# A change to a kernel

A Trainium2 kernel in Tile for eight cores. Each change is traced through the code before it is run; then its result is given, and at the end why.

## The inputs

From the reference program:

~~~python
D_MODEL = 2048
BATCH = 1
SEQ = 256
DEPTH = 2
GRID_W = 64
MLA_HEADS = 8
Q_LORA = 512
KV_LORA = 512
QK_NOPE = 128
QK_ROPE = 64
V_HEAD = 128
ROPE_THETA = 10000.0
Q_BLOCK = 128
NA_HEADS = 8
NA_HEAD_DIM = 128
NA_KH = 8
NA_KW = 16
D_FF = 4 * D_MODEL
EPS = 1e-6
MLA_W = MLA_HEADS * V_HEAD
NA_W = NA_HEADS * NA_HEAD_DIM
IN_WIDTHS = (Q_LORA, KV_LORA, QK_ROPE, NA_W, NA_W, NA_W, D_MODEL, D_MODEL)
IN_SPLITS = tuple(int(v) for v in np.cumsum(IN_WIDTHS)[:-1])
IN_TOTAL = int(sum(IN_WIDTHS))
kernel_name = "hybrid_mla_natten_sqrelu_encoder"
_drawn_inputs = setup_float32
def setup_float32(seed: int = 0) -> dict:
    key = jax.random.key(0)
    ks = jax.random.split(key, 16)
    f32 = jnp.float32
    def w(k, shape, fan_in):
        return jax.random.normal(k, shape, f32) * fan_in ** -0.5
    def gain(k, shape):
        return 1.0 + 0.01 * jax.random.normal(k, shape, f32)
    return {
        "x": jax.random.normal(ks[0], (BATCH, SEQ, D_MODEL), f32),
        "norm_mix": gain(ks[1], (DEPTH, D_MODEL)),
        "w_in": w(ks[2], (DEPTH, D_MODEL, IN_TOTAL), D_MODEL),
        "norm_qa": gain(ks[3], (DEPTH, Q_LORA)),
        "w_uq": w(ks[4], (DEPTH, Q_LORA, MLA_HEADS * (QK_NOPE + QK_ROPE)), Q_LORA),
        "norm_kva": gain(ks[5], (DEPTH, KV_LORA)),
        "w_ukv": w(ks[6], (DEPTH, KV_LORA, MLA_HEADS * (QK_NOPE + V_HEAD)), KV_LORA),
        "rpb": 0.02 * jax.random.normal(ks[7], (DEPTH, NA_HEADS, 2 * NA_KH - 1, 2 * NA_KW - 1), f32),
        "w_o_mla": w(ks[8], (DEPTH, MLA_W, D_MODEL), MLA_W),
        "w_o_na": w(ks[9], (DEPTH, NA_W, D_MODEL), NA_W),
        "w_out": w(ks[10], (DEPTH, D_MODEL, D_MODEL), D_MODEL),
        "norm_mlp": gain(ks[11], (DEPTH, D_MODEL)),
        "w_ff1": w(ks[12], (DEPTH, D_MODEL, D_FF), D_MODEL),
        "w_ff2": w(ks[13], (DEPTH, D_FF, D_MODEL), D_FF),
        "norm_final": gain(ks[14], (D_MODEL,)),
    }
def setup_float32(seed=0):
    import zlib
    import numpy as np
    out = dict(_drawn_inputs(seed))
    spreads = {}
    factors = {'norm_mix': 8.0,
     'norm_qa': 8.0,
     'norm_kva': 8.0,
     'rpb': 8.0,
     'norm_mlp': 4.886,
     'norm_final': 5.589}
    for name, (base, spread) in spreads.items():
        noise = np.random.default_rng([zlib.crc32(name.encode()), seed]).standard_normal(out[name].shape)
        drawn = base * np.exp(spread * noise) if base else spread * noise
        out[name] = __import__('jax').numpy.asarray(drawn.astype(out[name].dtype))
    for name, factor in factors.items():
        out[name] = (out[name] * factor).astype(out[name].dtype)
    return out
def setup_inputs():
    return {k: jnp.asarray(v).astype(jnp.bfloat16) for k, v in setup_float32(0).items()}
~~~

## The kernel

This version passes the check below. Parts that the changes do not touch are left out, as marked.

~~~python
import numpy as np
import concourse.bass as bass
from concourse import mybir
BF = mybir.dt.bfloat16
HF = mybir.dt.float16
FP = mybir.dt.float32
ALU = mybir.AluOpType
AF = mybir.ActivationFunctionType
AX = mybir.AxisListType
SYNC = (mybir.DependencyClass.Sync, mybir.DependencyReason.SCHED_ONLY)
ALL = ("core_a", "core_b", "hbm")
GROUPS = [list(range(8))]
EPS = 1e-6
D = 2048
S = 256
DEPTH = 2
# ... lines 17 to 28 left out
def _tables():
# ... lines 30 to 33 left out
    tq = np.concatenate([cos, cos, -sin, sin], axis=1).T
    nat = np.concatenate([cos, sin], axis=1).reshape(2, 128, 64).transpose(1, 0, 2)
# ... lines 36 to 58 left out
def _body(nc, tc, ins, out, cst, wp, ap, tp, pa, pb):
    def acc(shape=(128, 512), dt=FP):
        return pa.tile(list(shape), dt, name="acc", tag="acc")
    def sml(shape=(128, 512), dt=FP):
        return pb.tile(list(shape), dt, name="sml", tag="sml")
    def tmp(shape, dt, name, bufs=1):
        return tp.tile(list(shape), dt, name=name, tag=name, bufs=bufs)
    E = mybir.EngineType
# ... lines 67 to 79 stand in the diff
    growa = cst.tile([32, 128], BF, name="growa")
    growb = cst.tile([48, 128], BF, name="growb")
    nc.scalar.dma_start(out=growa[:], in_=ins["norm_mix"].rearrange("l (k p) -> (l k) p", p=128))
    nc.gpsimd.dma_start(out=growb[0:32], in_=ins["norm_mlp"].rearrange("l (k p) -> (l k) p", p=128))
    for l in range(DEPTH):
        nc.gpsimd.dma_start(out=growb[32 + 8 * l:36 + 8 * l], in_=ins["norm_qa"][l, :].rearrange("(k p) -> k p", p=128))
        nc.gpsimd.dma_start(out=growb[36 + 8 * l:40 + 8 * l], in_=ins["norm_kva"][l, :].rearrange("(k p) -> k p", p=128))
    tq = ctab[:, 0:256]
    rnat = ctab[:, 256:384].rearrange("p (t f) -> p t f", t=2)
    maskt = ctab[:, 384:448]
    idf = ctab[:, 448:576]
    idh = cst.tile([128, 128], HF, name="idh")
    idb = cst.tile([128, 128], BF, name="idb")
    jb = cst.tile([128, 128], BF, name="jb")
    onesf = cst.tile([128, 128], FP, name="onesf")
    nc.vector.memset(onesf[:], 1.0)
    mh = cst.tile([128, 4], FP, name="mh")
# ... lines 97 to 107 left out
    def load_in(l, names):
        win = ins["w_in"][l].rearrange("(k p) n -> p k n", p=128)
        for nm in names:
            base, n = wcols[nm]
            wide = 136 if nm == "v" else n
            t = wp.tile([128, 16, wide], BF, name="wi_" + nm, tag="wi_" + nm)
            pieces = 4
            for i in range(pieces):
                ks = slice(i * 16 // pieces, (i + 1) * 16 // pieces)
                wdma(t[:, ks, 0:n], win[:, ks, bass.ds(pid * n + base, n)])
            if nm == "v":
                wdma(t[:, :, 128:136], win[:, :, bass.ds(pid * 8 + 1024, 8)])
            W[l][nm] = t
    def load_up(l):
        w = W[l]
        uq = wp.tile([128, 4, 256], BF, name="uq", tag="uq")
# ... lines 124 to 126 left out
        w["ukv"] = wp.tile([128, 4, 256], BF, name="ukv", tag="ukv")
        wdma(w["ukv"][:], ins["w_ukv"][l].rearrange("(k p) n -> p k n", p=128))
    def load_o(l):
        w = W[l]
        to = wp.tile([128, 16, 256], BF, name="ff", tag="ff", bufs=8)
        w["w_o_na"], w["w_o_mla"] = to[:, 0:8], to[:, 8:16]
        w["w_out"] = wp.tile([128, 16, 256], BF, name="ff", tag="ff", bufs=8)
        for nm, k in (("w_o_na", 8), ("w_o_mla", 8), ("w_out", 16)):
            s = ins[nm][l].rearrange("(k p) n -> p k n", p=128)
            for i in range(k // 4):
                wdma(w[nm][:, 4 * i:4 * i + 4], s[:, 4 * i:4 * i + 4])
    def load_ff1(l, q):
        s = ins["w_ff1"][l].rearrange("(k p) n -> p k n", p=128)
        t = wp.tile([128, 16, 256], BF, name="ff", tag="ff", bufs=8)
        for i in range(4):
            wdma(t[:, 4 * i:4 * i + 4], s[:, 4 * i:4 * i + 4, q * 256:(q + 1) * 256])
        W[l].setdefault("ff1", []).append(t)
    def load_ff2(l, q):
        s = ins["w_ff2"][l].rearrange("(j p) n -> p j n", p=128)
        t = wp.tile([128, 8, 512], BF, name="ff", tag="ff", bufs=8)
# ... lines 147 to 161 stand in the diff
        for qy in range(4):
            base = (l * 15 + 7 - qy) * 127
            v = skew[base:base + 4 * 127]
            src = bass.AP(tensor=v.tensor, offset=v.offset, ap=[[1, 64], [127, 4], [1, 64]])
            nc.sync.dma_start(out=bias[64 * (qy % 2):64 * (qy % 2) + 64, l, qy // 2], in_=src)
# ... lines 167 to 172 stand in the diff
    load_ff2(0, 0)
    load_ff2(0, 1)
    gain = cst.tile([128, 80], FP, name="gain")
    def gain_T(rows, n, o):
        p = sml((128, 1024), BF)
        nc.tensor.transpose(p[:, 0:n], rows[:], idb[0:n, 0:n])
        nc.vector.tensor_copy(out=gain[:, o:o + n], in_=p[:, 0:n])
    gain_T(growa, 32, 0)
    gmix = lambda l, c: own[:, 2 * l + c:2 * l + c + 1]
    gmlp = lambda l, c: own[:, 4 + 2 * l + c:5 + 2 * l + c]
    gc = lambda l: own[:, 8 + l:9 + l]
# ... lines 184 to 196 stand in the diff
        nc.scalar.activation(out=sq[:, 0:n * 128], in_=src, func=AF.Square)
        def fin():
            p = sml()
            for i in range(n):
                mm(p[:, 0:1], sq[:, i * 128:(i + 1) * 128], onesf[:, 0:1], start=(i == 0), stop=(i == n - 1))
            nc.vector.tensor_copy(out=dst, in_=p[:, 0:1])
        return fin
    def send(cc, dst, src, sem):
        inc = cc.remote_dma_broadcast_einops(dst, src, remote_sem=cc.sems[sem], repeat="R p f -> S p R f")
# ... lines 206 to 249 stand in the diff
        nc.vector.tensor_copy(out=own[:, 2 * l:2 * l + 2], in_=gain[:, bass.ds(vpid * 2 + 16 * l, 2)])
# ... lines 251 to 263 stand in the diff
                ap.tile([128, 8, 256], HF, name="oen", tag="oen"), ap.tile([128, 2, 8, 128], HF, name="oem", tag="oem"))
    for l in range(DEPTH):
        w = W[l]
        last = l == DEPTH - 1
        def proj(p, wt, o, h):
            u = uk(h)
            for k in range(16):
                mm(p, wt[:, k, o:o + 128], u[:, k], start=(k == 0), stop=(k == 15))
        qa = tmp([128, 2, 128], HF, "na0")
        ka = tmp([128, 2, 128], HF, "na1")
        vn = tmp([128, 2, 128], HF, "vn")
        c2 = [tmp([128, 9], FP, f"c2{h}") for h in H]
        kpe = tmp([128, 2, 128], HF, "kpe")
        th = [[tmp([128, 2, 128], HF, f"th{g}{h}") for h in H] for g in "ab"]
        if l == 0:
            ce, c2e, oen, oem = mix_tiles()
            block = tc.collective(replica_groups=GROUPS, shared_outs=[ce[:], c2e[:], oen[:], oem[:]], sems=7)
            cc = block.__enter__()
        def lat(h, cc):
# ... lines 283 to 285 left out
            nc.vector.tensor_scalar(out=cp[:], in0=ps[:, 0:128], scalar1=gc(l), scalar2=None, op0=ALU.mult)
            send(cc, ce[:, h], cp[:], 2 * h)
            return sumsq_T(ps[:, 0:128], 1, c2[h][:, 0:1])
        held = {}
        def na_qk(nm, h, first=None):
            if first is not False:
                ps = acc()
                proj(ps[:, 0:128], w[nm], 0, h)
                held[nm, h] = ps
            if first is True:
# ... lines 296 to 341 stand in the diff
            sc = [1.0 if scales is None else scales[t] for t in H]
            for t in H:
                nc.vector.reduce_max(out=st[t][:, 0:1], in_=pS[t][:, 0:256], axis=AX.X)
                nc.vector.tensor_scalar(out=st[t][:, 1:2], in0=st[t][:, 0:1], scalar1=sc[t], scalar2=-1.0, op0=ALU.mult, op1=ALU.mult)
                nc.scalar.activation(out=P[t][:], in_=pS[t][:, 0:256], func=AF.Exp, bias=st[t][:, 1:2], scale=sc[t], accum_out=st[t][:, 2:3])
            for t in H:
                nc.vector.reciprocal(out=st[t][:, 3:4], in_=st[t][:, 2:3])
                nc.vector.tensor_scalar(out=P[t][:], in0=P[t][:], scalar1=st[t][:, 3:4], scalar2=None, op0=ALU.mult)
            return P
        def tp_(P, t):
            PT = tmp([128, 2, 128], HF, f"PT{t}")
            pt = sml((128, 1024), HF)
            for b in range(2):
                nc.tensor.transpose(pt[:, b * 128:(b + 1) * 128], P[:, b * 128:(b + 1) * 128], idh[:])
            if t == 0:
                nc.scalar.copy(out=PT[:].rearrange("p b t -> p (b t)"), in_=pt[:, 0:256])
            else:
                nc.vector.tensor_copy(out=PT[:].rearrange("p b t -> p (b t)"), in_=pt[:, 0:256])
# ... lines 360 to 394 stand in the diff
            na_qk("q", 0, False)
            na_qk("k", 0, False)
            f0()
            fin_b = res_b()
            na_v(0)
            gate(0, 0, 0)
            fin_b()
# ... lines 402 to 474 stand in the diff
            mm(p[:, 0:256], qpT[:, t], kpe[:].rearrange("p a b -> p (a b)"), start=True, stop=False)
            mm(p[:, 0:256], qnT[:, t], knT[:].rearrange("p a b -> p (a b)"), start=False, stop=True)
            pS.append(p)
        Pm = soft(pS, scq)
        gate(0, 1, 0)
        gate(0, 1, 1)
# ... lines 481 to 492 stand in the diff
        se = ap.tile([128, 2, 8, 1], FP, name="se", tag="se")
        hs = [tmp([128, 8, 128], HF, f"hs{h}") for h in H]
        yr = [ap.tile([128, 8, 256], HF, name=f"yr{h}", tag=f"yr{h}") for h in H]
        def y_na(h):
            t2 = tmp([128, 2, 128], FP, f"t2{h}")
            ps = acc()
            for c in range(2):
                for j in range(8):
                    mm(ps[:, c * 128:(c + 1) * 128], w["w_o_na"][:, j, c * 128:(c + 1) * 128], oen[:, j, h * 128:(h + 1) * 128],
# ... lines 502 to 517 left out
        def w_out(h, cc):
# ... lines 519 to 524 left out
            xg = tmp([128, 2, 128], HF, f"xg{h}")
            sx = tmp([128, 1], FP, f"sx{h}")
            nc.vector.scalar_tensor_tensor(out=xT[:, h], in0=ps[:, 0:256].rearrange("p (c t) -> p c t", c=2), scalar=0.5, in1=xT[:, h],
                                           op0=ALU.mult, op1=ALU.add)
            for c in range(2):
                nc.vector.scalar_tensor_tensor(out=xg[:, c], in0=xT[:, h, c], scalar=gmlp(l, c), in1=rin[h], op0=ALU.mult, op1=ALU.mult)
            send(cc, xe[:, h].rearrange("p r c t -> p r (c t)"), xg[:].rearrange("p c t -> p (c t)"), 2 + h)
            fin = sumsq_T(xT[:, h].rearrange("p c t -> p (c t)"), 2, sx[:])
            def done():
# ... lines 534 to 540 stand in the diff
                ps = acc()
                for j2 in range(2):
                    for r in range(8):
                        for ci in range(2):
                            mm(ps[:, j2 * 128:(j2 + 1) * 128], w["ff1"][jj][:, 2 * r + ci, j2 * 128:(j2 + 1) * 128], xe[:, h, r, ci],
                               start=(r == 0 and ci == 0), stop=(r == 7 and ci == 1))
                zr = tmp([128, 256], FP, "zr", bufs=2)
                nc.scalar.activation(out=zr[:], in_=ps[:, 0:256], func=AF.Relu, scale=0.25)
                nc.vector.tensor_tensor(out=hs[h][:, 2 * jj:2 * jj + 2].rearrange("p j t -> p (j t)"), in0=zr[:], in1=zr[:], op=ALU.mult)
# ... lines 550 to 565 left out
        def exchange(h, cc, sem):
            inc = cc.remote_dma_broadcast_einops(yr[h][:], ys[h][:], remote_sem=cc.sems[sem], rearrange="R P S F -> S P R F")
            cc.wait_inc(cc.sems[sem], inc, acquire=[yr[h][:]])
# ... lines 569 to 573 left out
        rm = [tmp([128, 1], FP, f"rm{h}") for h in H]
        rm2 = [tmp([128, 1], FP, f"rm2{h}") for h in H]
        ri = [tmp([128, 1], FP, f"ri{h}") for h in H]
        ys = [tmp([128, 8, 256], HF, f"ys{h}") for h in H]
        rf2 = [tmp([128, 128], FP, f"rf2{h}") for h in H] if not last else None
        rmb = [tmp([128, 128], FP, f"rmb{h}") for h in H] if not last else None
        xnat = ap.tile([128, 2, 256], FP, name="xnat", tag="xnat") if last else None
        with tc.collective(replica_groups=GROUPS, shared_outs=[me[:], xe[:], se[:]], sems=6) as cc:
            ta = y_na(0)
            y_mla(0, ta, cc)
            gate(1, 1, 1)
            tb = y_na(1)
            y_mla(1, tb, cc)
            load_ff2(l, 2)
            f0 = w_out(0, cc)
            f1 = w_out(1, cc)
            load_ff2(l, 3)
            if not last:
# ... lines 592 to 598 stand in the diff
                    rsqrt_mean(rm[h][:], rm[h][:], D)
                    nc.vector.tensor_tensor(out=rm2[h][:], in0=rm[h][:], in1=rinv[h], op=ALU.mult)
# ... lines 601 to 624 stand in the diff
            ce, c2e, oen, oem = mix_tiles()
# ... lines 626 to 644 stand in the diff
            def residual(h, l=l):
                ps = fold(h)
                y = tmp([128, 2, 128], FP, "y")
                us = tmp([128, 2, 128], HF, f"mg{h}")
                sx = tmp([128, 1], FP, f"sx{h}")
                nc.vector.tensor_tensor(out=y[:], in0=ps[:, 0:256].rearrange("p (c t) -> p c t", c=2),
                                        in1=rf2[h][:].unsqueeze(1).broadcast_to([128, 2, 128]), op=ALU.mult)
                nc.vector.tensor_tensor(out=xT[:, h], in0=y[:], in1=xT[:, h], op=ALU.add)
                for c in range(2):
                    nc.vector.scalar_tensor_tensor(out=us[:, c], in0=xT[:, h, c], scalar=gmix(l + 1, c), in1=rmb[h][:],
                                                   op0=ALU.mult, op1=ALU.mult)
                send(cc, ue[:, h].rearrange("p r c t -> p r (c t)"), us[:].rearrange("p c t -> p (c t)"), 7 + 2 * h)
                fin = sumsq_T(xT[:, h].rearrange("p c t -> p (c t)"), 2, sx[:])
                def done():
                    fin()
# ... lines 660 to 673 stand in the diff
            for q in range(2, 4):
                load_ff1(l + 1, q)
            load_ff2(l + 1, 0)
            load_ff2(l + 1, 1)
        else:
            gf = tmp([128, 256], BF, "gf")
            nc.gpsimd.dma_start(out=gf[:], in_=ins["norm_final"][bass.ds(gpid * 256, 256)].partition_broadcast(128))
            fe = ap.tile([128, 2, 8, 256], BF, name="fe", tag="ue")
# ... lines 682 to 687 stand in the diff
                    ps = fold(t)
                    nc.vector.scalar_tensor_tensor(out=xnat[:, t], in0=ps[:, 0:256], scalar=rm2[t][:], in1=xnat[:, t],
                                                   op0=ALU.mult, op1=ALU.add)
                    fs = tmp([128, 256], BF, f"fs{t}")
                    sf = tmp([128, 1], FP, f"sf{t}")
                    sq = tmp([128, 256], FP, "sq", bufs=2)
                    nc.scalar.activation(out=sq[:], in_=xnat[:, t], func=AF.Square, accum_out=sf[:])
# ... lines 695 to 703 stand in the diff
            for t in H:
                rf = tmp([128, 1], FP, f"rf{t}")
                total(rf[:], se[:, t])
                rsqrt_mean(rf[:], rf[:], D)
                fl = fe[:, t].rearrange("p r f -> p (r f)")
                nc.vector.tensor_scalar(out=fin[:, t, 0:1664], in0=fl[:, 0:1664], scalar1=rf[:], scalar2=None, op0=ALU.mult)
                nc.scalar.activation(out=fin[:, t, 1664:2048], in_=fl[:, 1664:2048], func=AF.Copy, scale=rf[:])
# ... lines 711 to 713 left out
~~~

## The check

Each version is built for the chip and then run in the instruction-level simulator with its race detector on. The run must end, and the outputs must be finite and agree with the reference within bounds. A version can fail by a data race, a semaphore race, a deadlock, NaN or inf, wrong values, a read of memory that it has not written, or a refusal by the build. The simulator fills memory that was never written with NaN and refuses most reads of bytes that still belong to an earlier tile. Tile gives a tile its slot at its first write; tiles of one tag take their slots in the order in which the code first writes them, while other ready work may be reordered; a deadlock over slots is found when the kernel is built.

## Change 1, to the kernel above

~~~diff
--- before.py
+++ after.py
@@ -67,13 +67,13 @@
     region = tc.manual_schedule(engines={E.PE, E.DVE, E.Activation, E.SP})
     region.__enter__()
     mm = nc.tensor.matmul
-    pid = nc.sync.partition_id()
-    gpid = nc.gpsimd.partition_id()
-    vpid = nc.vector.partition_id()
     xn = ap.tile([128, 2, D], BF, name="xn", tag="me")
     xin = ins["x"].rearrange("b (t p) d -> p (b t) d", p=128)
     for t in range(2):
         nc.sync.dma_start(out=xn[:, t], in_=xin[:, t])
+    pid = nc.sync.partition_id()
+    gpid = nc.gpsimd.partition_id()
+    vpid = nc.vector.partition_id()
     tabs = nc.inline_tensor(_tables(), name="tabs")
     ctab = cst.tile([128, 704], FP, name="ctab")
     nc.scalar.dma_start(out=ctab[:, 448:704], in_=tabs[:, 448:704])
@@ -147,15 +147,14 @@
         for i in range(4):
             wdma(t[:, 2 * i:2 * i + 2], s[:, 2 * i:2 * i + 2, q * 512:(q + 1) * 512])
         W[l].setdefault("ff2", []).append(t)
-    load_in(0, ["c"])
     v30 = tmp([30, 127], BF, "v30")
     nc.gpsimd.memset(v30[:], 0.0)
+    load_in(0, ["c"])
     nc.sync.dma_start(out=v30[:, 48:79], in_=ins["rpb"].rearrange("l h a b -> (l h a) b"))
-    xown = ap.tile([128, 2, 256], BF, name="xown", tag="xnat")
-    nc.sync.dma_start(out=xown[:], in_=xin[:, :, bass.ds(pid * 256, 256)])
     load_in(0, ["q"])
     skew = nc.dram_tensor("rpb_pad", [30 * 127], BF)
     nc.sync.dma_start(out=skew[:].rearrange("(q f) -> q f", q=30), in_=v30[:])
+    nc.sync.dma_start(out=ctab[:, 0:448], in_=tabs[:, 0:448])
     load_in(0, ["k"])
     bias = cst.tile([128, DEPTH, 2, 4, 64], BF, name="bias")
     for l in range(DEPTH):
@@ -167,6 +166,8 @@
     load_in(0, ["v"])
     load_up(0)
     load_in(0, ["ga", "gb"])
+    xown = ap.tile([128, 2, 256], BF, name="xown", tag="xnat")
+    nc.sync.dma_start(out=xown[:], in_=xin[:, :, bass.ds(pid * 256, 256)])
     load_o(0)
     for q in range(4):
         load_ff1(0, q)
@@ -184,13 +185,9 @@
     def rsqrt_mean(dst, src, n, fac=None):
         nc.vector.tensor_scalar(out=dst, in0=src, scalar1=1.0 / n if fac is None else fac, scalar2=EPS, op0=ALU.mult, op1=ALU.add)
         nc.gpsimd.tensor_tensor(out=dst, in0=dst, in1=mh[:, 0:dst.free_size()], op=ALU.pow)
-    def bcast_dg(nat):
-        dg = tmp([128, 128], FP, "dg", bufs=4)
-        nc.vector.tensor_scalar(out=dg[:], in0=idf, scalar1=nat, scalar2=None, op0=ALU.mult)
-        return dg
-    def bcast_mm(dg, dst):
+    def bcast_mm(nat, dst):
         p = sml()
-        mm(p[:, 0:128], onesf[:], dg[:], start=True, stop=True)
+        mm(p[:, 0:128], nat.broadcast_to([128, 128]), idf, start=True, stop=True)
         nc.scalar.copy(out=dst, in_=p[:, 0:128])
     def sumsq_T(src, n, dst):
         sq = tmp([128, 256], FP, "sq", bufs=2)
@@ -206,44 +203,28 @@
         cc.wait_inc(cc.sems[sem], inc, acquire=[dst])
     def total(dst, src):
         nc.vector.tensor_reduce(out=dst, in_=src.rearrange("p r o -> p (o r)"), axis=AX.X, op=ALU.add)
-    ue = ap.tile([128, 2, 8, 2, 128], HF, name="ue", tag="ue")
+    ue = ap.tile([128, 2, 8, 2, 128], BF, name="ue", tag="ue")
     uk = lambda h: ue[:, h].rearrange("p r c t -> p (r c) t")
-    xs = ap.tile([128, 2, D], HF, name="xs", tag="xe")
-    rn = [tmp([128, 1], FP, f"rn{t}") for t in range(2)]
+    rn = tmp([128, 2], FP, "rn")
+    ssx = tmp([128, 2, 2], FP, "ssx")
+    CS = 1408
     def sq_part(t):
-        ss = tmp([128, 2], FP, f"ss{t}")
-        junk = ap.tile([128, D], HF, name="junk", tag="ce")
-        CS = 1408
-        nc.scalar.activation(out=junk[:, 0:CS], in_=xn[:, t, 0:CS], func=AF.Square, accum_out=ss[:, 0:1])
+        junk = ap.tile([128, D], HF, name="junk", tag="xe")
+        nc.scalar.activation(out=junk[:, 0:CS], in_=xn[:, t, 0:CS], func=AF.Square, accum_out=ssx[:, t, 0:1])
         nc.vector.scalar_tensor_tensor(out=junk[:, CS:D], in0=xn[:, t, CS:D], scalar=1.0, in1=xn[:, t, CS:D],
-                                       op0=ALU.mult, op1=ALU.mult, accum_out=ss[:, 1:2])
-        return ss
-    def rs_part(t, ss):
-        nc.vector.tensor_tensor(out=rn[t][:], in0=ss[:, 0:1], in1=ss[:, 1:2], op=ALU.add)
-        rsqrt_mean(rn[t][:], rn[t][:], D)
-    def xs_part(t):
-        for b in range(2):
-            nc.vector.tensor_scalar(out=xs[:, t, b * 1024:(b + 1) * 1024], in0=xn[:, t, b * 1024:(b + 1) * 1024],
-                                    scalar1=rn[t][:], scalar2=None, op0=ALU.mult)
+                                       op0=ALU.mult, op1=ALU.mult, accum_out=ssx[:, t, 1:2])
     def t_part(t, b):
-        p = acc((128, 8, 128), HF)
+        p = acc((128, 8, 128), BF)
         for k in range(8):
-            nc.tensor.transpose(p[:, k], xs[:, t, (8 * b + k) * 128:(8 * b + k + 1) * 128], idh[:])
-        nd = 8 if b == 0 else 2
+            nc.tensor.transpose(p[:, k], xn[:, t, (8 * b + k) * 128:(8 * b + k + 1) * 128], idb[:])
+        nd = 8 if b == 0 else 3
         nc.vector.tensor_tensor(out=uk(t)[:, 8 * b:8 * b + nd], in0=p[:, 0:nd],
                                 in1=gain[:, 8 * b:8 * b + nd].unsqueeze(2).broadcast_to([128, nd, 128]), op=ALU.mult)
         for k in range(8 * b + nd, 8 * b + 8):
             nc.scalar.activation(out=uk(t)[:, k], in_=p[:, k - 8 * b], func=AF.Copy, scale=gain[:, k:k + 1])
-    s0 = sq_part(0)
-    rs_part(0, s0)
-    s1 = sq_part(1)
-    xs_part(0)
-    rs_part(1, s1)
-    t_part(0, 0)
-    xs_part(1)
-    t_part(0, 1)
-    t_part(1, 0)
-    t_part(1, 1)
+    for t in range(2):
+        for b in range(2):
+            t_part(t, b)
     gain_T(growb, 48, 32)
     own = cst.tile([128, 10], FP, name="own")
     for l in range(DEPTH):
@@ -251,13 +232,12 @@
         nc.vector.tensor_copy(out=own[:, 4 + 2 * l:6 + 2 * l], in_=gain[:, bass.ds(vpid * 2 + (32 + 16 * l), 2)])
         nc.vector.tensor_copy(out=own[:, 8 + l:9 + l], in_=gain[:, bass.ds(vpid + (64 + 8 * l), 1)])
     nc.vector.tensor_copy(out=jb[:], in_=ctab[:, 576:704])
-    nc.gpsimd.dma_start(out=ctab[:, 0:448], in_=tabs[:, 0:448])
     xT = ap.tile([128, 2, 2, 128], FP, name="xT", tag="xT")
     rin = [None, None]
     rinv = [None, None]
     rb = [None, None]
-    rbn = [None, None]
-    rbv = [None, None]
+    rbn = tmp([128, 2], FP, "rbn")
+    rbv = tmp([128, 2], FP, "rbv")
     H = (0, 1)
     def mix_tiles():
         return (ap.tile([128, 2, 8, 128], HF, name="ce", tag="ce"), ap.tile([128, 2, 8, 9], FP, name="c2e", tag="c2e"),
@@ -296,46 +276,40 @@
                 return
             ps = held.pop((nm, h))
             d, sc = (qa, 128 ** -0.5) if nm == "q" else (ka, 1.0)
-            if rb[h] is None:
-                nc.scalar.mul(d[:, h], ps[:, 0:128], sc)
-            else:
-                nc.vector.scalar_tensor_tensor(out=d[:, h], in0=ps[:, 0:128], scalar=sc, in1=rb[h], op0=ALU.mult, op1=ALU.mult)
+            nc.vector.scalar_tensor_tensor(out=d[:, h], in0=ps[:, 0:128], scalar=sc, in1=rb[h], op0=ALU.mult, op1=ALU.mult)
         def na_v(h):
             ps = acc()
             u = uk(h)
             for k in range(16):
                 mm(ps[:, 0:136], u[:, k], w["v"][:, k], start=(k == 0), stop=(k == 15))
-            sc = 1.0 if rbn[h] is None else rbn[h]
+            sc = rbn[:, h:h + 1]
             nc.scalar.activation(out=c2[h][:, 1:9], in_=ps[:, 128:136], func=AF.Copy, scale=sc)
             nc.scalar.activation(out=vn[:, h], in_=ps[:, 0:128], func=AF.Copy, scale=sc)
             send(cc, c2e[:, h], c2[h][:], 2 * h + 1)
-        def k_rope(h):
-            kd = tmp([128, 2, 64], HF, f"kd{h}")
-            r1 = tmp([128, 64], FP, "r1")
-            r2 = tmp([128, 64], FP, "r2")
-            four = lambda x: x.rearrange("p (a r i) -> p a r i", a=2, r=4)
-            kp = c2e[:, h, :, 1:9].rearrange("p (a r) i -> p a r i", a=2)
+        def k_rope():
+            kd = tmp([128, 2, 2, 64], HF, "kd")
+            r1 = tmp([128, 2, 64], FP, "r1")
+            r2 = tmp([128, 2, 64], FP, "r2")
+            four = lambda x: x.rearrange("p h (r i) -> p h r i", i=8)
             for dst, o in ((r1, 0), (r2, 32)):
-                tab = rnat[:, h, o:o + 32].rearrange("p (r i) -> p r i", r=4).unsqueeze(1).broadcast_to([128, 2, 4, 8])
-                nc.vector.tensor_tensor(out=four(dst[:]), in0=kp, in1=tab, op=ALU.mult)
-            nc.vector.tensor_tensor(out=kd[:, :, 0:32], in0=r1[:, 0:32].unsqueeze(1).broadcast_to([128, 2, 32]),
-                                    in1=r2[:, 32:64].unsqueeze(1).broadcast_to([128, 2, 32]), op=ALU.subtract)
-            nc.vector.tensor_tensor(out=kd[:, :, 32:64], in0=r1[:, 32:64].unsqueeze(1).broadcast_to([128, 2, 32]),
-                                    in1=r2[:, 0:32].unsqueeze(1).broadcast_to([128, 2, 32]), op=ALU.add)
+                for a in range(2):
+                    nc.vector.tensor_tensor(out=four(dst[:, :, 32 * a:32 * a + 32]), in0=c2e[:, :, 4 * a:4 * a + 4, 1:9],
+                                            in1=four(rnat[:, :, o:o + 32]), op=ALU.mult)
+            dup = lambda x: x.unsqueeze(2).broadcast_to([128, 2, 2, 32])
+            nc.vector.tensor_tensor(out=kd[:, :, :, 0:32], in0=dup(r1[:, :, 0:32]), in1=dup(r2[:, :, 32:64]), op=ALU.subtract)
+            nc.vector.tensor_tensor(out=kd[:, :, :, 32:64], in0=dup(r1[:, :, 32:64]), in1=dup(r2[:, :, 0:32]), op=ALU.add)
             return kd
-        def k_rope_T(kd, h):
+        def k_rope_T(kd):
             p = sml((128, 1024), HF)
-            nc.tensor.transpose(p[:, 0:128], kd[:].rearrange("p a b -> p (a b)"), idh[:])
-            nc.scalar.copy(out=kpe[:, h], in_=p[:, 0:128])
+            for h in H:
+                nc.tensor.transpose(p[:, h * 128:(h + 1) * 128], kd[:, h].rearrange("p a b -> p (a b)"), idh[:])
+            nc.scalar.copy(out=kpe[:].rearrange("p a b -> p (a b)"), in_=p[:, 0:256])
         def gate(g, h, c):
             ps = acc()
             proj(ps[:, 0:128], w["ga" if g == 0 else "gb"], c * 128, h)
-            src = ps[:, 0:128]
-            if rb[h] is not None:
-                gr = tmp([128, 128], FP, "gr", bufs=2)
-                nc.vector.tensor_tensor(out=gr[:], in0=src, in1=rb[h], op=ALU.mult)
-                src = gr[:]
-            nc.scalar.activation(out=th[g][h][:, c], in_=src, func=AF.Tanh, scale=0.5)
+            gr = tmp([128, 128], FP, "gr", bufs=2)
+            nc.vector.tensor_tensor(out=gr[:], in0=ps[:, 0:128], in1=rb[h], op=ALU.mult)
+            nc.scalar.activation(out=th[g][h][:, c], in_=gr[:], func=AF.Tanh, scale=0.5)
         def soft(pS, scales):
             st = [tmp([128, 4], FP, f"st{t}") for t in H]
             P = [tmp([128, 256], HF, f"P{t}") for t in H]
@@ -360,35 +334,55 @@
             return PT
         def pv(PT, v, dst):
             po = sml()
-            for b in range(2):
-                mm(po[:, 0:128], v[:, b], PT[:, b], start=(b == 0), stop=(b == 1))
-            nc.vector.tensor_copy(out=dst, in_=po[:, 0:128])
+            for t in H:
+                for b in range(2):
+                    mm(po[:, t * 128:(t + 1) * 128], v[:, b], PT[t][:, b], start=(b == 0), stop=(b == 1))
+            nc.vector.tensor_copy(out=dst, in_=po[:, 0:256])
+        def rot_copies():
+            nc.vector.tensor_copy(out=w["uq"][:, :, 192:224], in_=w["uq"][:, :, 160:192])
+            nc.vector.tensor_copy(out=w["uq"][:, :, 224:256], in_=w["uq"][:, :, 128:160])
+        def scores():
+            pS = []
+            for t in H:
+                p = acc()
+                mm(p[:, 0:256], jb[:], bias[:, l, t].rearrange("p y x -> p (y x)"), start=True, stop=False)
+                mm(p[:, 0:256], qa[:, t], ka[:].rearrange("p a b -> p (a b)"), start=False, stop=True)
+                pS.append(p)
+            return soft(pS, None)
         if l == 0:
             f0 = lat(0, cc)
+            sq_part(0)
             f1 = lat(1, cc)
-            na_qk("q", 0)
+            sq_part(1)
+            nc.vector.tensor_tensor(out=rn[:], in0=ssx[:, :, 0], in1=ssx[:, :, 1], op=ALU.add)
+            rsqrt_mean(rbn[:], rn[:], D)
             f0()
-            na_qk("q", 1)
             f1()
+            na_qk("q", 0, True)
+            na_qk("q", 1, True)
+            for h in H:
+                rbt = tmp([128, 128], FP, f"rin0{h}")
+                bcast_mm(rbn[:, h:h + 1], rbt[:])
+                rin[h] = rb[h] = rbt[:]
+            nc.vector.tensor_tensor(out=rbv[:], in0=rbn[:], in1=rbn[:], op=ALU.mult)
+            nc.vector.tensor_scalar(out=rbv[:], in0=rbv[:], scalar1=1.0 / 512, scalar2=None, op0=ALU.mult)
+            ri0 = tmp([128, 2], FP, "ri0")
+            nc.vector.reciprocal(out=ri0[:], in_=rbn[:])
+            for h in H:
+                rinv[h] = ri0[:, h:h + 1]
+                na_qk("q", h, False)
             na_qk("k", 0)
             na_qk("k", 1)
-            p = sml((128, 2, 2, 128), BF)
-            for t in range(2):
-                for c in range(2):
-                    nc.tensor.transpose(p[:, t, c], xown[:, t, c * 128:(c + 1) * 128], idb[:])
-            nc.vector.tensor_copy(out=xT[:], in_=p[:])
+            na_v(0)
             nc.vector.tensor_tensor(
                 out=bias[:].rearrange("p l t y x -> p (l t y) x"),
                 in0=bias[:].rearrange("p l t y x -> p (l t y) x"),
                 in1=maskt.unsqueeze(1).broadcast_to([128, 16, 64]), op=ALU.add)
-            na_v(0)
             na_v(1)
-            for h in H:
-                rt, rbt = tmp([128, 1], FP, f"rin{h}"), tmp([128, 128], FP, f"rin0{h}")
-                nc.vector.reciprocal(out=rt[:], in_=rn[h][:])
-                bcast_mm(bcast_dg(rn[h][:]), rbt[:])
-                rin[h], rinv[h] = rbt[:], rt[:]
+            Pn = scores()
+            rot_copies()
         else:
+            rot_copies()
             factor, factor_mm = fac
             f0 = lat(0, cc)
             factor_mm(0, factor(0), lambda: (na_qk("q", 0, True), na_qk("k", 0, True)))
@@ -402,73 +396,59 @@
             gate(0, 0, 1)
             gate(1, 0, 0)
             f1 = lat(1, cc)
-            factor_mm(1, factor(1), lambda: (na_qk("q", 1, True), na_qk("k", 1, True)))
-            na_qk("q", 1, False)
+            factor_mm(1, factor(1), lambda: (na_qk("k", 1, True),))
             na_qk("k", 1, False)
             f1()
             na_v(1)
-        pS = []
-        for t in H:
-            p = acc()
-            mm(p[:, 0:256], jb[:], bias[:, l, t].rearrange("p y x -> p (y x)"), start=True, stop=False)
-            mm(p[:, 0:256], qa[:, t], ka[:].rearrange("p a b -> p (a b)"), start=False, stop=True)
-            pS.append(p)
-        Pn = soft(pS, None)
+            na_qk("q", 1)
+            Pn = scores()
         uq, ukv = w["uq"], w["ukv"]
-        nc.vector.tensor_copy(out=uq[:, :, 192:224], in_=uq[:, :, 160:192])
-        nc.vector.tensor_copy(out=uq[:, :, 224:256], in_=uq[:, :, 128:160])
         knT = tmp([128, 2, 128], HF, "knT")
         qnT = tmp([128, 2, 128], HF, "qnT")
         qpT = tmp([128, 2, 128], HF, "qpT")
         vm = tmp([128, 2, 128], HF, "vm")
-        scq, pks, skd = [], [], []
+        flat = lambda x: x.rearrange("p a b -> p (a b)")
+        pq, pk = acc(), acc()
+        for o in range(2):
+            for h in H:
+                for j in range(4):
+                    mm(pq[:, o * 256 + h * 128:o * 256 + (h + 1) * 128], uq[:, j, o * 128:(o + 1) * 128], ce[:, h, j], start=(j == 0), stop=(j == 3))
         for h in H:
-            pk, pq = acc(), sml()
             for j in range(4):
-                mm(pq[:, 0:128], uq[:, j, 0:128], ce[:, h, j], start=(j == 0), stop=(j == 3))
+                mm(pk[:, h * 128:(h + 1) * 128], ukv[:, j, 0:128], ce[:, h, 4 + j], start=(j == 0), stop=(j == 3))
+        for h in H:
             for j in range(4):
-                mm(pq[:, 128:256], uq[:, j, 128:256], ce[:, h, j], start=(j == 0), stop=(j == 3))
-            for j in range(4):
-                mm(pk[:, 0:128], ukv[:, j, 0:128], ce[:, h, 4 + j], start=(j == 0), stop=(j == 3))
-            for j in range(4):
-                mm(pk[:, 128:256], ce[:, h, 4 + j], ukv[:, j, 128:256], start=(j == 0), stop=(j == 3))
-            nc.scalar.copy(out=qnT[:, h], in_=pq[:, 0:128])
-            nc.vector.tensor_tensor(out=qpT[:, h], in0=pq[:, 128:256], in1=tq[:, h * 128:(h + 1) * 128], op=ALU.mult)
-            pks.append(pk)
-        sns = [tmp([128, 2], FP, f"sn{h}") for h in H]
-        for h in H:
-            sn = sns[h]
-            nc.vector.tensor_reduce(out=sn[:], in_=c2e[:, h, :, 0].rearrange("p (g r) -> p g r", g=2), axis=AX.X, op=ALU.add)
-            if rb[h] is None:
-                rsqrt_mean(sn[:], sn[:], 512)
-            else:
-                rsqrt_mean(sn[:], sn[:], 512, rbv[h])
-        for h in H:
-            sn = sns[h]
-            if rb[h] is not None:
-                nc.vector.tensor_scalar(out=sn[:], in0=sn[:], scalar1=rbn[h], scalar2=None, op0=ALU.mult)
-            skd.append(bcast_dg(sn[:, 1:2]))
-            sq_ = tmp([128, 1], FP, f"scq{h}")
-            nc.vector.tensor_scalar(out=sq_[:], in0=sn[:, 0:1], scalar1=192 ** -0.5, scalar2=None, op0=ALU.mult)
-            scq.append(sq_[:])
-            nc.scalar.activation(out=vm[:, h], in_=pks[h][:, 128:256], func=AF.Copy, scale=sn[:, 1:2])
-        kd = [k_rope(h) for h in H]
+                mm(pk[:, 256 + h * 128:256 + (h + 1) * 128], ce[:, h, 4 + j], ukv[:, j, 128:256], start=(j == 0), stop=(j == 3))
+        nc.scalar.copy(out=flat(qnT[:]), in_=pq[:, 0:256])
+        nc.vector.tensor_tensor(out=flat(qpT[:]), in0=pq[:, 256:512], in1=tq, op=ALU.mult)
+        op_ = tmp([128, 2, 2, 128], HF, "op")
+        PT = [tp_(Pn[t], t) for t in H]
+        pv(PT, vn, flat(op_[:, 0]))
+        send(cc, oen[:], flat(op_[:, 0]), 4)
+        sn = tmp([128, 2, 2], FP, "sn")
+        nc.vector.tensor_reduce(out=sn[:], in_=c2e[:, :, :, 0].rearrange("p h (g r) -> p h g r", g=2), axis=AX.X, op=ALU.add)
+        nc.vector.tensor_tensor(out=sn[:], in0=sn[:], in1=rbv[:].unsqueeze(2).broadcast_to([128, 2, 2]), op=ALU.mult)
+        nc.vector.tensor_scalar(out=sn[:], in0=sn[:], scalar1=EPS, scalar2=None, op0=ALU.add)
+        nc.gpsimd.tensor_tensor(out=flat(sn[:]), in0=flat(sn[:]), in1=mh[:], op=ALU.pow)
+        kd = k_rope()
+        nc.vector.tensor_tensor(out=sn[:], in0=sn[:], in1=rbn[:].unsqueeze(2).broadcast_to([128, 2, 2]), op=ALU.mult)
+        sq_ = tmp([128, 2], FP, "scq")
+        nc.vector.tensor_scalar(out=sq_[:], in0=sn[:, :, 0], scalar1=192 ** -0.5, scalar2=None, op0=ALU.mult)
+        scq = [sq_[:, h:h + 1] for h in H]
         if l == 0:
             gate(0, 0, 0)
             gate(0, 0, 1)
         else:
             gate(1, 0, 1)
+        k_rope_T(kd)
+        skb = tmp([128, 2, 128], FP, "skb")
+        p = sml()
         for h in H:
-            k_rope_T(kd[h], h)
+            mm(p[:, h * 128:(h + 1) * 128], sn[:, h, 1:2].broadcast_to([128, 128]), idf, start=True, stop=True)
+        nc.scalar.copy(out=flat(skb[:]), in_=p[:, 0:256])
+        nc.vector.tensor_tensor(out=flat(knT[:]), in0=pk[:, 0:256], in1=flat(skb[:]), op=ALU.mult)
         for h in H:
-            skb = tmp([128, 128], FP, "skb", bufs=2)
-            bcast_mm(skd[h], skb[:])
-            nc.vector.tensor_tensor(out=knT[:, h], in0=pks[h][:, 0:128], in1=skb[:], op=ALU.mult)
-        op_ = tmp([128, 2, 2, 128], HF, "op")
-        PT = [tp_(Pn[t], t) for t in H]
-        for t in H:
-            pv(PT[t], vn, op_[:, 0, t])
-        send(cc, oen[:], op_[:, 0].rearrange("p a b -> p (a b)"), 4)
+            nc.scalar.activation(out=vm[:, h], in_=pk[:, 256 + h * 128:384 + h * 128], func=AF.Copy, scale=sn[:, h, 1:2])
         pS = []
         for t in H:
             p = acc()
@@ -481,12 +461,18 @@
         if l == 0:
             gate(1, 0, 0)
         PT = [tp_(Pm[t], t) for t in H]
+        pv(PT, vm, flat(op_[:, 1]))
         for t in H:
-            pv(PT[t], vm, op_[:, 1, t])
             send(cc, oem[:, t], op_[:, 1, t], 5 + t)
         if l == 0:
             gate(1, 0, 1)
         gate(1, 1, 0)
+        if l == 0:
+            p = sml((128, 2, 2, 128), BF)
+            for t in range(2):
+                for c in range(2):
+                    nc.tensor.transpose(p[:, t, c], xown[:, t, c * 128:(c + 1) * 128], idb[:])
+            nc.vector.tensor_copy(out=xT[:], in_=p[:])
         block.__exit__(None, None, None)
         me = ap.tile([128, 2, 8, 2, 128], HF, name="me", tag="me")
         xe = ap.tile([128, 2, 8, 2, 128], HF, name="xe", tag="xe")
@@ -534,7 +520,7 @@
                 fin()
                 send(cc, se[:, h], sx[:], 4 + h)
             return done
-        def ff1(h, cc, hooks):
+        def ff1(h, hooks):
             for jj in range(4):
                 for f in hooks.get(jj, ()):
                     f()
@@ -592,7 +578,6 @@
                 load_in(l + 1, ["c", "q", "k", "v"])
                 load_up(l + 1)
                 load_in(l + 1, ["ga", "gb"])
-            dgs = []
             def stats():
                 for h in H:
                     total(rm[h][:], se[:, h])
@@ -601,24 +586,18 @@
                     nc.vector.tensor_scalar(out=rm2[h][:], in0=rm2[h][:], scalar1=rm2[h][:], scalar2=16.0, op0=ALU.mult, op1=ALU.mult)
                     if not last:
                         nc.vector.reciprocal(out=ri[h][:], in_=rm[h][:])
-                        dgs.append((bcast_dg(rm[h][:]), bcast_dg(rm2[h][:])))
             def rm_bcast():
                 for h in H:
-                    bcast_mm(dgs[h][0], rmb[h][:])
-                    bcast_mm(dgs[h][1], rf2[h][:])
+                    bcast_mm(rm[h][:], rmb[h][:])
+                    bcast_mm(rm2[h][:], rf2[h][:])
             def to_nat():
                 for t in H:
                     p = sml()
                     for c in range(2):
                         nc.tensor.transpose(p[:, c * 128:(c + 1) * 128], xT[:, t, c], idf)
                     nc.vector.tensor_copy(out=xnat[:, t], in_=p[:, 0:256])
-            ff1(0, cc, {1: [f0, f1]})
-            stats()
-            ff1(1, cc, {1: [to_nat] if last else [rm_bcast]})
-        if not last:
-            load_o(l + 1)
-            load_ff1(l + 1, 0)
-            load_ff1(l + 1, 1)
+            ff1(0, {1: [f0, f1]})
+        stats()
         se = ap.tile([128, 2, 8, 1], FP, name="se2", tag="se2")
         if not last:
             ue = ap.tile([128, 2, 8, 2, 128], HF, name="ue", tag="ue")
@@ -626,19 +605,18 @@
             block = tc.collective(replica_groups=GROUPS, shared_outs=[yr[0][:], yr[1][:], ue[:], se[:], ce[:], c2e[:], oen[:], oem[:]], sems=13)
             cc = block.__enter__()
             def factor(h):
-                rn, rv, rt = tmp([128, 1], FP, f"rbn{h}"), tmp([128, 1], FP, f"rbv{h}"), tmp([128, 1], FP, f"rin{h}")
-                total(rn[:], se[:, h])
-                rsqrt_mean(rn[:], rn[:], D)
-                nc.vector.reciprocal(out=rt[:], in_=rn[:])
-                nc.vector.tensor_tensor(out=rn[:], in0=rn[:], in1=ri[h][:], op=ALU.mult)
-                dg = bcast_dg(rn[:])
-                nc.vector.tensor_scalar(out=rv[:], in0=rn[:], scalar1=rn[:], scalar2=1.0 / 512, op0=ALU.mult, op1=ALU.mult)
-                rbn[h], rbv[h], rinv[h] = rn[:], rv[:], rt[:]
-                return dg
-            def factor_mm(h, dg, before):
+                rn, rv, rt = rbn[:, h:h + 1], rbv[:, h:h + 1], tmp([128, 1], FP, f"rin{h}")
+                total(rn, se[:, h])
+                rsqrt_mean(rn, rn, D)
+                nc.vector.reciprocal(out=rt[:], in_=rn)
+                nc.vector.tensor_tensor(out=rn, in0=rn, in1=ri[h][:], op=ALU.mult)
+                nc.vector.tensor_scalar(out=rv, in0=rn, scalar1=rn, scalar2=1.0 / 512, op0=ALU.mult, op1=ALU.mult)
+                rinv[h] = rt[:]
+                return rn
+            def factor_mm(h, rn, before):
                 before()
                 rbt = tmp([128, 128], FP, f"rb{h}")
-                bcast_mm(dg, rbt[:])
+                bcast_mm(rn, rbt[:])
                 rb[h] = rbt[:]
                 nc.vector.tensor_tensor(out=rmb[h][:], in0=rmb[h][:], in1=rbt[:], op=ALU.mult)
                 rin[h] = rmb[h][:]
@@ -660,14 +638,19 @@
                     send(cc, se[:, h], sx[:], 8 + 2 * h)
                 return done
             for r in range(8):
+                if r == 1:
+                    rm_bcast()
                 ff2_part(0, r)
             exchange(0, cc, 11)
+            fins = []
+            ff1(1, {3: [lambda: fins.append(residual(0))]})
+            load_o(l + 1)
+            load_ff1(l + 1, 0)
+            load_ff1(l + 1, 1)
             for r in range(8):
-                if r == 4:
-                    fin_a = residual(0)
                 ff2_part(1, r)
-                if r == 5:
-                    fin_a()
+                if r == 1:
+                    fins[0]()
             exchange(1, cc, 12)
             res_b = lambda: residual(1)
             fac = (factor, factor_mm)
@@ -682,6 +665,8 @@
             fin = ap.tile([128, 2, D], BF, name="fin", tag="xe")
             with tc.collective(replica_groups=GROUPS, shared_outs=[yr[0][:], yr[1][:], fe[:], se[:]], sems=6) as cc:
                 for r in range(8):
+                    if r == 1:
+                        to_nat()
                     ff2_part(0, r)
                 exchange(0, cc, 4)
                 def finish(t):
@@ -695,9 +680,8 @@
                     nc.vector.tensor_tensor(out=fs[:], in0=xnat[:, t], in1=gf[:], op=ALU.mult)
                     send(cc, fe[:, t], fs[:], 2 * t)
                     send(cc, se[:, t], sf[:], 2 * t + 1)
+                ff1(1, {3: [lambda: finish(0)]})
                 for r in range(8):
-                    if r == 4:
-                        finish(0)
                     ff2_part(1, r)
                 exchange(1, cc, 5)
                 finish(1)
~~~

### Trace

1. The diff, in order.
- `pid`, `gpid`, `vpid` move behind the `xn` DMAs.
- `v30` memset precedes `load_in(0, ["c"])`; the `ctab[:, 0:448]` load moves to SP; the `xown` load moves later (tag `xnat`).
- `bcast_dg` goes; `bcast_mm` takes a step-0 stationary operand.
- First `ue` becomes BF; `xs` goes; `junk` takes tag `xe`; `rn`, `ssx`, `rbn`, `rbv` become shared tiles.
- `t_part` transposes raw `xn` through `idb`, so layer 0 is scaled late by `rb`/`rbn`.
- `k_rope`, `k_rope_T`, `pv`, q/k up-projections and `sn` handle both halves at once; the `oen` send moves up and the `xT` fill to the block's end.
- `ff1(1)`, `stats`, `rm_bcast`, `to_nat`, `load_o` and `load_ff1` move around or into the final collective.

2. Early loads. Does anything use `pid` before its new line? The lines between contain only `xn`, `xin[:, t]`, with static indices. `load_in` comes later. The two `ctab` loads cover columns 0:448 and 448:704, which are disjoint, and `tq`, `rnat`, `maskt` lie in the first (0:256, 256:384, 384:448). Their readers come later in the code, on the same tile. `memset(v30)` still precedes the `v30[:, 48:79]` DMA.

3. `bcast_mm`. The Trainium skill's TensorE page gives `lhsT.T @ rhs`. With lhsT[k,m] = nat[k] and rhs = identity, out[m,n] = nat[n]: the same row broadcast as ones times diag(nat). Both operands are fp32 in SBUF and the output is 128 fp32 columns. A step of 0 lies in the free dimension; partitions still step one row. `rm[h][:]`, `rbn[:, h:h + 1]` and `sn[:, h, 1:2]` are all [128,1].

4. Layer 0 normalisation. Are all consumers rescaled now that `ue` holds x·gain without rms? `na_qk`: `in1=rb[h]`. `na_v`: `scale=rbn[:, h:h+1]` for both v and the rope columns. `gate`: `in1=rb[h]`. `lat` stays unscaled, with its square sum in c2 column 0. Then sn = (sum·rbv + EPS)^-0.5 with rbv = rbn²/512, times rbn, which is r/sqrt(mean((r c)²)+eps). That covers q (`scq`), k (`skb`) and v (`vm`). `rin`, `rinv` hold r and 1/r as before. The algebra closes.

5. Who writes `rbn` first? In layer 0 `sq_part(0)`, `sq_part(1)` fill all four `ssx` columns, the sum goes to `rn`, and `rsqrt_mean(rbn[:], rn[:], D)` writes two columns using `mh[:, 0:2]`. `na_qk(.., True)` only holds PSUM; `rb[h]` is set before `na_qk("q", h, False)`. Layer 1 fills column h in `factor(h)`, and `factor_mm(h)` sets `rb[h]` before the False call. `na_qk("q", 1)` comes after `factor_mm(1)`. `sn` reads both `rbv` columns after both factors. `mh[:]` is now read whole, four columns; its fill is among left-out lines, so all four columns being filled is not visible.

6. `junk` under tag `xe`: 4096 bytes in a slot whose `xe` needs 2·8·2·128·2 = 8192. `ce` is now live during `sq_part`, so the old tag would have collided; `xe` is first written in the following collective. The second `junk` follows the first, with no reader. ACT writes 0:1408 and DVE 1408:2048. `xn` (tag `me`) is read by `t_part` and `sq_part`, both before `me` is created.

7. Dtypes. `t_part` uses BF `xn`, BF `idb`, BF PSUM tile of 8·128·2 = 2048 bytes, one bank. The first eight planes go through DVE; for b=1 DVE takes gains 8 to 10 and ACT 11 to 15, so every k is written. The layer-1 `ue` stays HF, and `uk` looks `ue` up at call time; the layer-0 `gate(1,1,1)` runs before `ue` is rebound.

8. PSUM. `pq` is written at offsets 0, 128, 256, 384: 512 fp32, one bank. Does each later `start=True` destroy finished columns? The Trainium skill's PSUM page says `first_mm` clears bits over the bank and not data; the groups run one after another on PE, so no open group loses bits. `pk` likewise: k at 0:256, v at 256:512. `qpT` takes `pq[:, 256:512]` (o=1, h·128) against `tq` of 256 columns. One PSUM input per DVE operation: `qpT`, `knT`, `gr` each pair PSUM with SBUF. The pool touches only SBUF in `pow`.
`pk` is the one accumulator kept across the gates, where two `pk` were kept before, so slot demand drops. Two held q tiles in layer 0 are also not above layer 1's former q and k pair.

9. `k_rope`. For a=0: `c2e[:, :, 0:4, 1:9]` is [128,2,4,8]; a=1 takes ranks 4:8. Output `dst[:, :, 32a:32a+32]` splits to the same shape, and `rnat[:, :, o:o+32]` too. `dup` yields [128,2,2,32], equal to `kd[..., 0:32]`. These use three free dimensions; the Trainium skill's operand page lists `tensor_tensor` as three 3-D patterns, which fits if partitions are counted apart. Rotation signs match the removed lines.

10. `pv`: PT[0], PT[1] into po 0:128 and 128:256, copied to flat `op_[:, 0]`, which precedes the `oen` send; `op_[:, 1]` precedes the `oem` sends. PT tiles are reused after `pv` has read them in program order. `bias` is masked before `scores()`; `rot_copies` precedes the `uq` matmuls in both layers.

11. Reordered tail, layer 0. `stats()` runs before `se` is rebound, so it reads the old `se`, whose sends wait inside the closed block after `f0`, `f1` at jj=1. `rm_bcast` at r=1 precedes `residual(0)`. Then `exchange(0)`, `ff1(1)` with `residual(0)` at jj=3, so jj=3's matmuls fill the last of `hs[1]` before `ff2_part(1,0)`. `fins[0]()` at r=1 finds one entry.
Does PE wait in a ring? At jj=3 it may need peers' exchange 0, which every core issues after its own r=0..7, before that point. No dependence on `ff1(1)`.

12. Slots of tag `ff`, eight: o, out, ff1×4, ff2_0, ff2_1; ff2_2 and ff2_3 take o and out. Next-layer o and out take ff1_0, ff1_1; ff1'_0, ff1'_1 take ff1_2, ff1_3. All four releases are in `ff1(1)`, which now stands before these loads in the code. SP therefore does not wait on something behind it. Then ff1'_2, ff1'_3 wait on ff2_0, ff2_1 after `ff2_part(1, 7)`.

13. Last layer. `to_nat` at r=1 writes `xnat` after `xown` was consumed in layer 0 and before `finish(0)` at jj=3. `fin` (tag `xe`) is first written after `ff1(1)` has read `xe`. `finish` sees the new `se`. `ff1` lost its `cc` argument, and all printed calls match.
The `xT` fill at layer 0's block end precedes its first use in `w_out`, and `xown` is loaded well before.

14. Weighing. No printed access lacks a writer or an order. The riskiest new access is `ff1(1)` reading `xe[:, 1]` after its collective closed; the `acquire=[dst]` wait in that block's send closes it, and `fin` is written only later. Residual doubt lies in the unseen `mh` fill, the broadcast stationary operand, and slots within left-out `ff2_part`/`fold`. The forecast is a pass.

Verdict before the run: it passes the check (chance of passing: 80 in 100).

### Result

The version deadlocked.

~~~text
concourse.bass_interp.DeadlockException: Deadlock detected!
Tile ff_1557 (needed by I-1559, InstDMACopy from kernel.py::103) is waiting for a slot of tag 'ff' (without tag= or offset=, a tile's tag is its name) of pool 'wts' (bufs=8); all of that tag's slots are held by ff_1019, ff_203, ff_208, ff_213, ff_218, ff_223, ff_228, ff_930.
Tile ri0_816 (needed by I-1220, InstReciprocal from kernel.py::588) is waiting for a slot of tag 'ri0' (without tag= or offset=, a tile's tag is its name) of pool 'tmp' (bufs=1); all of that tag's slots are held by ri0_426.
If the tiles on a line above must be live at the same time, raise bufs= for their tag or give some of them another tag.
Core 0, ins I-1221, InstTensorReduce from kernel.py::205 deadlocked waiting for instruction I-1220, InstReciprocal from kernel.py::588 to start in instruction I-1221
Core 0, ins I-1222, InstTensorScalarPtr from kernel.py::186 deadlocked waiting for instruction I-1221, InstTensorReduce from kernel.py::205 to complete in instruction I-1222
Core 0, ins I-1223, InstTensorTensor from kernel.py::187 deadlocked waiting for instruction I-1222, InstTensorScalarPtr from kernel.py::186 to complete in instruction I-1223
Core 0, ins I-1224, InstTensorTensor from kernel.py::585 deadlocked waiting for instruction I-1223, InstTensorTensor from kernel.py::187 to complete in instruction I-1224
Core 0, ins I-1224, InstTensorTensor from kernel.py::585 deadlocked waiting for instruction I-1222, InstTensorScalarPtr from kernel.py::186 to start in instruction I-1224
Core 0, ins I-1225, InstTensorScalarPtr from kernel.py::586 deadlocked waiting for instruction I-1224, InstTensorTensor from kernel.py::585 to complete in instruction I-1225
Core 0, ins I-1226, InstReciprocal from kernel.py::588 deadlocked waiting for instruction I-1223, InstTensorTensor from kernel.py::187 to complete in instruction I-1226
[cut]
~~~

## Trying a fix

The new `ri0 = tmp([128, 2], FP, "ri0")` takes the tag that `f"ri{h}"` forms for `ri[0]`, with bufs=1. Both `rinv[h]` are columns of it (ri0_426). In `stats()`, h=0 reads column 0, then I-1220 writes `ri[0]`, ri0_816, and needs the slot. The last reader of ri0_426 is h=1's `rm2` product, I-1224, behind I-1220 on DVE: a cycle. I-1221 to I-1223 are h=1's `total` and `rsqrt_mean`. Formerly `rinv[h]` had tags rin0 and rin1. The ff_1557 line follows: PE's `rm_bcast` waits for `stats()`, so `ff1(1)` never frees an `ff` slot. The message is cut after I-1226. The repair is a separate tag; two buffers would only hide the clash. No other new printed name meets such a formed name.

~~~diff
--- before.py
+++ after.py
@@ -367,5 +367,5 @@
             nc.vector.tensor_tensor(out=rbv[:], in0=rbn[:], in1=rbn[:], op=ALU.mult)
             nc.vector.tensor_scalar(out=rbv[:], in0=rbv[:], scalar1=1.0 / 512, scalar2=None, op0=ALU.mult)
-            ri0 = tmp([128, 2], FP, "ri0")
+            ri0 = tmp([128, 2], FP, "rinv")
             nc.vector.reciprocal(out=ri0[:], in_=rbn[:])
             for h in H:
~~~

With tag `rinv`, `ri[0]` finds its own slot free, `stats()` runs on, and `rm_bcast`, `ff2_part` and `ff1(1)` can release the `ff` slots. The extra cost is one tag with 8 bytes per partition of data, which should fit after the `dg` buffers went. The remaining risk is a fault after `stats()` that the deadlock hid, such as the left-out fill of `mh` or the order of the moved tail. A pass is more likely. Chance of passing: 77 in 100.

The patched version gave wrong values.

~~~text
AssertionError: relative error 4.051022e-02 > 2e-2
assert 0.040510218199160244 < 0.02
~~~

### A second try, on top of the first

The run ends with finite values, so the slot fault is gone and a numerical one it hid shows: 4.05e-2 against 2e-2. The likely source is layer 0's `ue`, which the change makes BF. It holds x times gain, previously rounded to HF. BF carries 8 significant bits against HF's 11, so each element errs by up to 2^-9 instead of 2^-12. `norm_mix` is scaled by 8, so NA queries and keys have a spread near 8, and scores after 128 ** -0.5 one near 64. A random error near 0.15 percent in both moves a logit by about 0.1, and `Exp` passes that on. MLA adds to it. Exact transposes of `xn` may stay BF. The products need HF, which layer 1's `ue` kept and `mm` took with BF weights.

~~~diff
--- before.py
+++ after.py
@@ -204,5 +204,5 @@
     def total(dst, src):
         nc.vector.tensor_reduce(out=dst, in_=src.rearrange("p r o -> p (o r)"), axis=AX.X, op=ALU.add)
-    ue = ap.tile([128, 2, 8, 2, 128], BF, name="ue", tag="ue")
+    ue = ap.tile([128, 2, 8, 2, 128], HF, name="ue", tag="ue")
     uk = lambda h: ue[:, h].rearrange("p r c t -> p (r c) t")
     rn = tmp([128, 2], FP, "rn")
~~~

`ue` returns to eight times finer rounding while the raw-x transposes and late scaling stay. Values of a few times 8 are far below the HF limit of 65504, the slot size is unchanged at 2 bytes per element, and no order changes. The recounted algebra of `rb`, `rbn` and `sn` shows no other error. What remains is a slip in `mh` or another left-out line, so a pass is likely. Chance of passing: 86 in 100.

The patched version passed the check.

The pass confirms both edits together: a separate tag, then HF for the first `ue`. It does not prove the estimate of the logit error, and the patched version was not run on a chip. The patch cures both faults without added order and gives up only BF storage of that `ue`. Two statements are false. "two buffers would only hide the clash": they would break the cycle. "up to 2^-9 instead of 2^-12": 8 and 11 significant bits give 2^-8 and 2^-11.

## Why change 1 failed

The deciding rule, one slot for a tag with `bufs=1`, taken at first write and held until the tile's last use, comes from the code, the section on the check and the message. Before the change, each `rinv[h]` had a tile of its own, in a tag that `ri` did not share, so the slot of `ri[0]` was free when `stats()` reached it.

The second fault follows from dtypes. A sound access order says nothing about rounding: a value is rounded to the dtype of the tile that stores it. `x` is bfloat16, so transposing it through a BF tile loses nothing. Its product with `gain` is a new value, and a BF `ue` rounds it eight times more coarsely than HF. Scaling later by `rb` or `rbn` cannot restore lost bits, and `Exp` turns an absolute error in a score into a relative error in its weight. The drop from a failing to a passing comparison on that dtype alone bears this out. Before the change, both `xs` and `ue` were HF.

On a chip. The build stops while the instructions are being ordered, so no program exists and nothing reaches a chip.

The trace in hindsight. Step 4 stopped short at "`rin`, `rinv` hold r and 1/r as before". That is true of the values, but it did not check the tile that holds them. Step 5 listed the writers of `rbn` and never asked which other tile bears the new tag. Step 11 placed `stats()` against `se` but did not run its loop for h=0 and h=1. Step 12 counted slots for `ff` only, and step 14 looked for slot doubt in the left-out functions, though the clash is between printed lines.

Evaluating `f"ri{h}"` at h=0 and putting it beside the literal `"ri0"` would have shown the clash. Two trips of the loop would then have shown the write of `ri[0]` ahead of the read of `rinv[1]`.

Step 11 also says the `se` sends "wait inside the closed block". `wait_inc` executes nothing there; the later reads of `se` wait for the count.

Step 7 checked that the dtypes fit and that all planes are written, and noted that layer 1 keeps HF, but did not ask what BF costs the products. The factor 8 on `norm_mix` and the bound of 2e-2 made that question matter. The patched version keeps the raw transposes and late scaling, with HF for the products.

To carry over. When a change adds or renames a tile, expand every formatted name or tag in that pool and look for the same string. For a match, count the tiles that must be live together against `bufs`. Where the new tile must take an old tile's slot, check, trip by trip, that no use of the old tile stands behind the new tile's first write, in one engine's issue order or through a chain of waits. Where a tile's dtype changes, ask also whether it stores a copy or a new product, and follow the rounding error to the compared output, above all through an exponential.
